# A change to a kernel

A Trainium2 kernel in raw Bass. Each change is traced through the code before it is run; then its result is given, and at the end why.

## The inputs

From the reference program:

~~~python
D_MODEL = 1024
BATCH = 1
SEQ = 512
DEPTH = 2
CHUNK = 64
N_MEM = 256
NORM_EPS = 1e-6
GROUP_NORM_EPS = 64e-5
A_HEAD_DIM = 128
A_WIDTH = D_MODEL // 2
A_HEADS = A_WIDTH // A_HEAD_DIM
CONV_WIDTH = 4
A_COLS = 4 * A_WIDTH + 2 * A_HEADS
B_HEAD_DIM = 64
B_WIDTH = D_MODEL // 2
B_HEADS = B_WIDTH // B_HEAD_DIM
B_DECAY_LORA = 64
B_ICLR_LORA = 64
B_GATE_LORA = 128
B_COLS = 3 * B_WIDTH + B_DECAY_LORA + B_ICLR_LORA + B_GATE_LORA
B_SPLIT_IDX = (B_WIDTH, 2 * B_WIDTH, 3 * B_WIDTH, 3 * B_WIDTH + B_DECAY_LORA,
               3 * B_WIDTH + B_DECAY_LORA + B_ICLR_LORA)
AB_COLS = A_COLS + B_COLS
MIX_WIDTH_AB = A_WIDTH + B_WIDTH
C_KEY_DIM = 128
C_HEADS = D_MODEL // C_KEY_DIM
C_VAL_DIM = D_MODEL // C_HEADS
C_KEY_WIDTH = C_HEADS * C_KEY_DIM
C_VAL_WIDTH = C_HEADS * C_VAL_DIM
C_COLS = 2 * C_KEY_WIDTH + 2 * C_VAL_WIDTH
XA_HEADS = 4
XA_HEAD_DIM = D_MODEL // XA_HEADS
N_GROUPS = 4
EXPERTS_PER_GROUP = 4
N_EXPERTS = N_GROUPS * EXPERTS_PER_GROUP
~~~

The reference program's inputs, by name, type and shape:

~~~text
x: float32 [1, 512, 1024]
mem: float32 [1, 256, 1024]
norm_mix: float32 [2, 1024]
norm_xattn: float32 [2, 1024]
norm_mem: float32 [2, 1024]
norm_ffn: float32 [2, 1024]
norm_final: float32 [1024]
ab_w_in: float32 [1, 1024, 3848]
ab_conv: float32 [1, 4, 1536]
ab_a_log: float32 [1, 4]
ab_dt_bias: float32 [1, 4]
ab_onorm: float32 [1, 128]
ab_shift_mu: float32 [1, 1792]
ab_w0: float32 [1, 512]
ab_w2: float32 [1, 64, 512]
ab_a0: float32 [1, 512]
ab_a2: float32 [1, 64, 512]
ab_g2: float32 [1, 128, 512]
ab_k_k: float32 [1, 512]
ab_k_a: float32 [1, 512]
ab_r_k: float32 [1, 8, 64]
ab_ln_w: float32 [1, 512]
ab_ln_b: float32 [1, 512]
ab_w_out: float32 [1, 1024, 1024]
c_w_in: float32 [1, 1024, 4096]
c_lb_param: float32 [2, 1024]
c_onorm: float32 [1, 128]
c_w_out: float32 [1, 1024, 1024]
xa_wq: float32 [2, 1024, 1024]
xa_wkv: float32 [2, 1024, 2048]
xa_wo: float32 [2, 1024, 1024]
moe_w_group: float32 [2, 1024, 4]
moe_b_group: float32 [2, 4]
moe_w_expert: float32 [2, 1024, 16]
moe_b_expert: float32 [2, 16]
moe_w1: float32 [2, 16, 1024, 256]
moe_w3: float32 [2, 16, 1024, 256]
moe_w2: float32 [2, 16, 256, 1024]
~~~

## The kernel

This version passes the check below. Parts that the changes do not touch are left out, as marked.

~~~python
from contextlib import ExitStack
import numpy as np
import concourse.bass as bass
from concourse import mybir
F32 = mybir.dt.float32
F32R = mybir.dt.float32r
I32 = mybir.dt.int32
ALU = mybir.AluOpType
ACT = mybir.ActivationFunctionType
AX = mybir.AxisListType
P = 128
D = 1024
# ... lines 13 to 18 left out
CHEADS = 8
# ... lines 20 to 42 left out
B_IN, B_AOUT, B_XA0, B_CIN = 0, 15, 19, 35
B_COUT, B_XA1 = 51, 55
NBLK = 71
SPLIT = [(B_IN, 15), (B_XA0 + 8, 8), (B_CIN, 16), (B_XA1 + 8, 8)]
BEFORE = {b: sum(n for f, n in SPLIT if f < first) + b - first for first, count in SPLIT for b in range(first, first + count)}
def build(nc, wst, moe13, moe2, par_d, con_d, x_d, mem_d, out_d, rows_d):
    ctx = ExitStack()
    with ctx:
# ... lines 51 to 53 left out
        def S(name):
            if name not in sems:
                sems[name] = ctx.enter_context(nc.semaphore(name))
            return sems[name]
# ... lines 58 to 65 left out
        proj = sb("proj", [P, 32, T])
# ... lines 67 to 106 left out
        def norm_act(act, step, k, src, n, ready=None):
# ... lines 108 to 148 left out
        def project_pe(pe, first, count, src, n, tokens_out=False):
            def body(i, b):
                w = ring[:, b % RING, :].rearrange("p (k n) -> p k n", k=DT)
                pe.wait_ge(S(f"weights{b % RING}"), (b // RING + 1 + i) * 16)
                for h in range(2):
                    bk = bank[(2 * b + h) % 4]
                    pe.wait_ge(S(f"tile_free{h}"), b + RING * i + 1)
# ... lines 156 to 186 left out
        def project_split_pe(pe, first, count, k):
            def body(i, b):
                wh, wl = (a[b % RING][:, :].rearrange("p (k n) -> p k n", k=DT) for a in (w_hi, w_lo))
                pe.wait_ge(S("w_split"), BEFORE[b] + RING * i + 1)
                for h in range(2):
                    bk = bank[(2 * b + h) % 4]
                    pe.wait_ge(S(f"tile_free{h}"), b + RING * i + 1)
# ... lines 194 to 202 left out
        def drain(eng, first, count, halves, write):
            last = max([f + n for f, n in SPLIT if f <= first < f + n] + [0])
            def body(i, b):
                for h in halves:
                    eng.wait_ge(S(f"tile_ready{h}"), b + RING * i + 1)
                    write(h, i, b, bank[(2 * b + h) % 4]).then_inc(S(f"tile_free{h}"), 1)
# ... lines 209 to 220 left out
        def drain_copies(act_or_dve, eng, first, count, half, buf, base, n):
# ... lines 222 to 226 left out
            drain(eng, first, count, [half], write)
        def drain_residual(dve, first, count=4, at=0):
# ... lines 229 to 232 left out
            dve.wait_ge(S("tile_free1"), 2 + first + count)
# ... lines 234 to 325 left out
        def delta_prep_dve(dve, step):
            dve.wait_ge(S("tile_free0"), 2 + N_A)
            dve.wait_ge(S("tile_free1"), 2 + N_A)
# ... lines 329 to 357 left out
        def delta_prep_act(act, step):
            act.wait_ge(S("tile_free0"), 2 + N_A)
            act.wait_ge(S("tile_free1"), 2 + N_A)
# ... lines 361 to 368 left out
            for i in range(N_IN - N_A):
                for j in (2 * i, 2 * i + 1):
                    if j < 12:
                        act.wait_ge(S("a_conv"), j + 1)
                        nc.scalar.activation(proj[:, j, :], W[j % 2], ACT.Silu).then_inc(S("a_silu"), 1)
                if i == 6:
                    for h in range(AH):
                        step(nc.scalar.activation(proj[:, 12 + h, :], proj[:, 12 + h, :], ACT.Silu))
# ... lines 377 to 815 left out
        def mixer0_dve(dve, step):
            delta_prep_dve(dve, step)
            dve.wait_ge(S("tile_free0"), 2 + N_IN)
            dve.wait_ge(S("tile_free1"), 2 + N_IN)
# ... lines 820 to 903 left out
        UN = 8
        UNITS = UN * CHEADS
        sbk = [bank[0], bank[1], bank[7]]
        def ended(u, after):
            h, r = divmod(u - after + 1, UN)
            return [h - 1] if r == 0 and 1 <= h <= CHEADS else []
        def halves(ap, s):
            return ap.rearrange("p (b x s) -> p b x s", x=2, s=s)
        def middle(ap, s):
            return halves(ap, s)[:, :, 0, s - 1:s].broadcast_to([P, T // (2 * s), s])
        lbv, oml = small[:, 200:208], small[:, 208:216]
        eC = small[:, 216:224].rearrange("p (a c) -> p a c", a=2)
        def hgrn_dve(dve, step):
            nc.vector.tensor_tensor(small[:, 192:200], par[:, PC["lb"]:PC["lb"] + 8], par[:, PC["lb"] + 8:PC["lb"] + 16],
                                    ALU.subtract).then_inc(S("c_lb"), 1)
            drain_copies("dve", dve, B_CIN, 8, 1, proj, 0, T)
            for i in range(8):
                for h in (2 * i, 2 * i + 1) if i < 4 else ():
                    f = proj[:, 8 + h, :]
                    dve.wait_ge(S("c_sig"), h + 1)
                    nc.vector.tensor_scalar(f, f, oml[:, h:h + 1], lbv[:, h:h + 1], ALU.mult, ALU.add).then_inc(S("c_f"), 1)
                for h in (2 * i - 8, 2 * i - 7) if i >= 4 else ():
                    g = proj[:, 8 + h, :]
                    dve.wait_ge(S("c_ln"), h + 1)
                    step(nc.vector.tensor_tensor_scan(g, reset, g, 0.0, ALU.mult, ALU.add))
                drain_copies("dve", dve, B_CIN + 8 + i, 1, 1, proj, 16 + 2 * i, T)
            dve.wait_ge(S("tile_free0"), 2 + B_COUT)
            dve.wait_ge(S("tile_free1"), 2 + B_COUT)
            for h in range(CHEADS):
                nc.vector.tensor_scalar(hT[:, h, :], W[h], oml[:, h:h + 1], None, ALU.mult).then_inc(S("c_f"), 1)
            dve.wait_ge(S("c_f"), 2 * CHEADS)
            def spread(u):
                h, li = divmod(u, UN)
                if li == 7:
                    return
                n, s = 7 * h + li, LEVELS[li]
                g = proj[:, 8 + h, :]
                if n >= 3:
                    dve.wait_ge(S("c_e"), n - 2)
                nc.vector.tensor_tensor(halves(Dt[n % 3], s)[:, :, 1, :], halves(g, s)[:, :, 1, :], middle(g, s),
                                        ALU.subtract).then_inc(S("c_d"), 1)
            def queries(u):
                h, li = divmod(u, UN)
                if li == 7:
                    return
                n, s = 7 * h + li, LEVELS[li]
                dve.wait_ge(S("c_e"), n + 1)
                if n >= 3:
                    dve.wait_ge(S("c_s"), u - 2 - (1 if li < 3 and h > 0 else 0))
                nc.vector.tensor_tensor(halves(Qs[n % 3], s)[:, :, 1, :], halves(proj[:, h, :], s)[:, :, 1, :],
                                        halves(Et[n % 3], s)[:, :, 1, :], ALU.mult).then_inc(S("c_q"), 1)
            def gather(u):
                h, li = divmod(u, UN)
                acc = chunks(ACC[h % 2])
                if li == 0:
                    if h >= 2:
                        dve.wait_ge(S("c_o"), h - 1)
                    step(nc.vector.memset(ACC[h % 2], 0.0))
                dve.wait_ge(S("c_s"), u + 1)
                m = lvl[li] if li < 7 else ident
                nc.vector.copy_predicated(acc, over4(m).bitcast(I32), chunks(sbk[u % 3][:, :])).then_inc(S("c_acc"), 1)
                dve.wait_ge(S("c_acc"), u + 1)
            def rest(h):
                g = proj[:, 8 + h, :]
                last = chunks(g)[:, :, P - 1:P].broadcast_to([P, CH, P])
                if h >= 2:
                    dve.wait_ge(S("c_turned"), h - 1)
                nc.vector.tensor_tensor(chunks(KD[h % 2]), last, chunks(g), ALU.subtract).then_inc(S("c_rest"), 1)
            def decayed_q(h):
                dve.wait_ge(S("c_tail_e"), h + 1)
                nc.vector.tensor_tensor(proj[:, h, :], proj[:, h, :], proj[:, 8 + h, :], ALU.mult).then_inc(S("c_qg"), 1)
            def states(h):
                dve.wait_ge(S("c_incr"), h + 1)
                if h >= 1:
                    dve.wait_ge(S("c_o"), h)
                st = chunks(St[h % 2])
                step(nc.vector.tensor_copy(st[:, 1, :], bank[4][:, 0:P]))
                step(nc.vector.scalar_tensor_tensor(out=st[:, 2, :], in0=st[:, 1, :], scalar=eC[:, h % 2, 1:2],
                                                    in1=bank[4][:, P:2 * P], op0=ALU.mult, op1=ALU.add))
                nc.vector.scalar_tensor_tensor(out=st[:, 3, :], in0=st[:, 2, :], scalar=eC[:, h % 2, 2:3],
                                               in1=bank[4][:, 2 * P:3 * P], op0=ALU.mult, op1=ALU.add).then_inc(S("c_state"), 1)
            def close(h):
                o = hT[:, h, :]
                dve.wait_ge(S("head_rstd"), h + 1 + 20)
                step(nc.vector.scalar_tensor_tensor(out=o, in0=o, scalar=pc("onC"), in1=rst, op0=ALU.mult, op1=ALU.mult))
# ... lines 989 to 995 stand in the diff
                    queries(u)
                if 0 <= u - 2 < UNITS:
                    gather(u - 2)
                for h in ended(u, 1):
# ... lines 1000 to 1008 stand in the diff
            act.wait_ge(S("c_lb"), 1)
            step(nc.scalar.activation(lbv, small[:, 192:200], ACT.Sigmoid, scale=-1.0))
            step(nc.scalar.activation(oml, small[:, 192:200], ACT.Sigmoid))
            drain_copies("act", act, B_CIN, 8, 0, proj, 0, T)
            act.wait_ge(S("tile_free1"), 2 + B_CIN + 8)
            for i in range(8):
                for h in (2 * i, 2 * i + 1) if i < 4 else ():
                    nc.scalar.activation(W[h], proj[:, 8 + h, :], ACT.Sigmoid, scale=-1.0).then_inc(S("c_sigk"), 1)
                    act.wait_ge(S("c_sigk"), h + 1)
                    nc.scalar.activation(proj[:, 8 + h, :], proj[:, 8 + h, :], ACT.Sigmoid).then_inc(S("c_sig"), 1)
                for h in (2 * i, 2 * i + 1) if i < 4 else ():
                    nc.scalar.activation(proj[:, h, :], proj[:, h, :], ACT.Silu).then_inc(S("c_silu"), 1)
# ... lines 1021 to 1026 stand in the diff
            def exps(u):
                h, li = divmod(u, UN)
                if li == 7:
                    return
                n = 7 * h + li
                act.wait_ge(S("c_d"), n + 1)
                act.wait_ge(S("c_dk"), n + 1)
                if n >= 3:
                    act.wait_ge(S("c_q"), n - 2)
                    act.wait_ge(S("c_k"), n - 2)
# ... lines 1037 to 1045 stand in the diff
                    act.wait_ge(S("c_rest"), h + 1)
                    step(nc.scalar.activation(KD[h % 2], KD[h % 2], ACT.Exp))
                    if h >= 2:
                        act.wait_ge(S("c_state"), h - 1)
                    step(nc.scalar.activation(eC[:, h % 2, :], proj[:, 8 + h, P - 1:T:P], ACT.Exp))
                    nc.scalar.activation(proj[:, 8 + h, :], proj[:, 8 + h, :], ACT.Exp).then_inc(S("c_tail_e"), 1)
                for h in ended(u, 4):
                    act.wait_ge(S("c_turned"), h + 1)
                    if h >= 1:
# ... lines 1055 to 1066 stand in the diff
                        act.wait_ge(S("c_done"), h)
                    nc.scalar.activation(rst, lnt, ACT.Exp, scale=-0.5).then_inc(S("head_rstd"), 1)
        def hgrn_pool(pool):
            pool.wait_ge(S("tile_free1"), 2 + B_COUT)
            nc.gpsimd.memset(X_keys, 0.0).then_inc(S("zero_set"), 1)
            pool.wait_ge(S("zero_set"), 2)
            def spread(u):
                h, li = divmod(u, UN)
                if u >= UNITS or li == 7:
                    return
                n, s, g = 7 * h + li, LEVELS[li], proj[:, 8 + h, :]
                if n >= 3:
                    pool.wait_ge(S("c_e"), n - 2)
                nc.gpsimd.tensor_tensor(halves(Dt[n % 3], s)[:, :, 0, :], middle(g, s), halves(g, s)[:, :, 0, :],
                                        ALU.subtract).then_inc(S("c_dk"), 1)
# ... lines 1082 to 1088 stand in the diff
                if u < UNITS and li < 7:
                    n, s = 7 * h + li, LEVELS[li]
                    pool.wait_ge(S("c_e"), n + 1)
                    if n >= 3:
                        pool.wait_ge(S("c_s"), u - 2 - (1 if li < 3 and h > 0 else 0))
                    nc.gpsimd.tensor_tensor(halves(Ks[n % 3], s)[:, :, 0, :], halves(hT[:, h, :], s)[:, :, 0, :],
                                            halves(Et[n % 3], s)[:, :, 0, :], ALU.mult).then_inc(S("c_k"), 1)
                for h in ended(u, 3):
                    pool.wait_ge(S("c_tail_e"), h + 1)
                    nc.gpsimd.tensor_tensor(KD[h % 2], KD[h % 2], hT[:, h, :], ALU.mult).then_inc(S("c_kd"), 1)
# ... lines 1099 to 1105 stand in the diff
                        pe.wait_ge(S("c_acc"), u - 2)
                    n = 7 * h + li
                    k, q = hT[:, h, :], proj[:, h, :]
                    if li < 7:
                        pe.wait_ge(S("c_q"), n + 1)
                        pe.wait_ge(S("c_k"), n + 1)
                        k, q = Ks[n % 3], Qs[n % 3]
                    for c in range(CH):
                        mm = nc.tensor.matmul(sbk[u % 3][:, c * P:c * P + P], chunks(k)[:, c, :], chunks(q)[:, c, :],
                                              start=True, stop=True)
                    mm.then_inc(S("c_s"), 1)
                for h in ended(u, 3):
                    if h > 0:
                        pe.wait_ge(S("c_tok"), h)
                    for c in range(CH):
                        nc.tensor.transpose(bank[3][:, c * P:c * P + P], chunks(proj[:, 16 + h, :])[:, c, :], ident)
                    pe.wait_ge(S("c_kd"), h + 1)
                    for c in range(CH):
                        mm = nc.tensor.transpose(bank[2][:, c * P:c * P + P], chunks(KD[h % 2])[:, c, :], ident)
                    mm.then_inc(S("c_turned"), 1)
                for h in ended(u, 5):
                    pe.wait_ge(S("c_tok"), h + 1)
                    if h > 0:
                        pe.wait_ge(S("c_state"), h)
                    for c in range(CH - 1):
# ... lines 1131 to 1137 stand in the diff
                    if h > 0:
                        pe.wait_ge(S("c_oset"), h)
                    for c in range(CH):
                        if c > 0:
                            nc.tensor.matmul(bank[5][:, c * P:c * P + P], chunks(St[h % 2])[:, c, :], chunks(proj[:, h, :])[:, c, :],
                                             start=True, stop=False)
# ... lines 1144 to 1150 stand in the diff
                    nc.tensor.matmul(bank[6][:, :], ones, sqt, start=True, stop=True).then_inc(S("head_summed"), 1)
        memn = proj[:, 24:32, :]
        PX = [work[:, 2 * i:2 * i + 2, :].rearrange("p a (t n) -> p (a t) n", n=M) for i in range(2)]
        PXT = W[4:6]
        mx = small[:, 224:232].rearrange("p (a t) -> p a t", a=2)
        sm = small[:, 232:240].rearrange("p (a t) -> p a t", a=2)
        XSC = (D // XH) ** -0.5
        def sbank(x):
            return [bank[4 + 2 * (x % 2) + i][:, :].rearrange("p (t n) -> p t n", n=M) for i in range(2)]
        def xattn_dve(dve, step, L):
            for x in range(XH):
                n = XH * L + x
                dve.wait_ge(S("x_scores"), n + 1)
                if x >= 1:
                    dve.wait_ge(S("x_probs"), n)
                for i in range(2):
                    step(nc.vector.tensor_reduce(mx[:, x % 2, 2 * i:2 * i + 2], sbank(x)[i], AX.X, ALU.max))
                nc.vector.tensor_scalar(mx[:, x % 2, :], mx[:, x % 2, :], -XSC, None, ALU.mult).then_inc(S("x_max"), 1)
                dve.wait_ge(S("x_exp"), n + 1)
                step(nc.vector.reciprocal(sm[:, x % 2, :], sm[:, x % 2, :]))
                for t in range(CH):
                    ins = nc.vector.tensor_scalar(PX[x % 2][:, t, :], PX[x % 2][:, t, :], sm[:, x % 2, t:t + 1], None, ALU.mult)
                ins.then_inc(S("x_probs"), 1)
                dve.wait_ge(S("x_turned"), n + 1)
                step(nc.vector.tensor_copy(PXT[0], bank[0][:, :]))
                nc.vector.tensor_copy(PXT[1], bank[1][:, :]).then_inc(S("x_pt"), 1)
        def xattn_act(act, step, L):
            def out(x):
                act.wait_ge(S("x_out"), XH * L + x + 1)
                step(nc.scalar.activation(hT[:, 2 * x, :], bank[2][:, :], ACT.Copy))
                step(nc.scalar.activation(hT[:, 2 * x + 1, :], bank[3][:, :], ACT.Copy))
                nc.scalar.activation(x_hi[:, 2 * x, :], bank[2][:, :], ACT.Copy).then_inc(S("x_high"), 1)
                nc.scalar.activation(x_hi[:, 2 * x + 1, :], bank[3][:, :], ACT.Copy).then_inc(S("x_high"), 1)
                act.wait_ge(S("x_high"), DT * (3 * L + 2) + 2 * x + 2)
                act.sem_inc(S("x_o"), 1)
            for x in range(XH):
                n = XH * L + x
                act.wait_ge(S("x_max"), n + 1)
                if x >= 2:
                    act.wait_ge(S("x_turned"), n - 1)
                for t in range(CH):
                    ins = nc.scalar.activation(PX[x % 2][:, t, :], sbank(x)[t // 2][:, t % 2, :], ACT.Exp, bias=mx[:, x % 2, t:t + 1],
                                               scale=XSC, accum_out=sm[:, x % 2, t:t + 1])
                    if t < CH - 1:
                        step(ins)
                ins.then_inc(S("x_exp"), 1)
                if x > 0:
                    out(x - 1)
            out(XH - 1)
        def xattn_pe(pe, L):
            first = B_XA0 if L == 0 else B_XA1
            pe.wait_ge(S("tile_free0"), 2 + first + 12)
            pe.wait_ge(S("tile_free1"), 2 + first + 12)
            def scores(x):
                if x >= 2:
                    pe.wait_ge(S("x_exp"), XH * L + x - 1)
                for t in range(CH):
                    for d in range(2):
                        mm = nc.tensor.matmul(sbank(x)[t // 2][:, t % 2, :], chunks(proj[:, 16 + 2 * x + d, :])[:, t, :],
                                              proj[:, 2 * x + d, 0:M], start=(d == 0), stop=(d == 1))
                mm.then_inc(S("x_scores"), 1)
            scores(0)
            for x in range(XH):
                n = XH * L + x
                if x + 1 < XH:
                    scores(x + 1)
                pe.wait_ge(S("x_probs"), n + 1)
                if x > 0:
                    pe.wait_ge(S("x_pt"), n)
                for m in range(2):
                    for t in range(CH):
                        mm = nc.tensor.transpose(bank[m][:, t * P:t * P + P], PX[x % 2][:, t, m * P:m * P + P], ident)
                mm.then_inc(S("x_turned"), 1)
                pe.wait_ge(S("x_pt"), n + 1)
                if x > 0:
                    pe.wait_ge(S("x_o"), n)
                for d in range(2):
                    for m in range(2):
                        mm = nc.tensor.matmul(bank[2 + d][:, :], proj[:, 8 + 2 * x + m, d * P:d * P + P], PXT[m],
                                              start=(m == 0), stop=(m == 1))
# ... lines 1231 to 1285 left out
        def moe_dve(dve, step, L):
# ... lines 1287 to 1363 left out
            if L == 0:
                split_weights_dve(dve, B_CIN)
# ... lines 1366 to 1374 left out
        def moe_act(act, step, L):
# ... lines 1376 to 1387 left out
            with act.Fori(0, turns) as i:
# ... lines 1389 to 1392 left out
                for u in range(2):
                    n = 2 * i + (base + u)
                    act.wait_ge(S("m_h"), n + 3)
                    nc.scalar.activation(hs[u], bank[2 + u][:, 0:FF], ACT.Silu).then_inc(S("m_silu"), 1)
# ... lines 1397 to 1408 left out
        def moe_pe(pe, L):
# ... lines 1410 to 1437 left out
            with pe.Fori(0, turns) as i:
# ... lines 1439 to 1447 left out
                def out_half(u, half):
                    for a in range(2):
                        mm = nc.tensor.matmul(ybank[u][half][:, :], hidT[u][:, a, :], w2e[u][:, a, half * T:half * T + T],
# ... lines 1451 to 1494 left out
        def moe_pool(pool, L):
# ... lines 1496 to 1510 left out
            if L == 0:
                split_weights_pool(pool, B_CIN, 2)
# ... lines 1513 to 1541 left out
        def _(sp):
# ... lines 1543 to 1568 left out
            load_blocks(B_CIN, 2)
            load_blocks(B_CIN + 2, 16)
            load_mem("c_done", CHEADS)
# ... lines 1572 to 1579 left out
        def _(act):
# ... lines 1581 to 1588 left out
            for L in range(2):
# ... lines 1590 to 1594 left out
                act.wait_ge(S("b_done") if L == 0 else S("c_done"), BT if L == 0 else CHEADS)
                act.wait_ge(S("mem_in"), 16 * (L + 1))
                norm_act(act, step, 4 * L + 1, memn, M)
                for h in range(2):
                    act.wait_ge(S(f"tile_free{h}"), 2 + fx)
# ... lines 1600 to 1606 left out
                act.wait_ge(S("tile_free1"), 2 + fx + 12)
                xattn_act(act, step, L)
                norm_act(act, step, 4 * L + 3, xT, T,
                         lambda t: act.wait_ge(S(f"tile_free{t % 2}"), 2 + fx + 12 + t // 2 + 1))
# ... lines 1611 to 1614 left out
        def _(pe):
# ... lines 1616 to 1623 left out
            for L in range(2):
                fx = first_xa[L]
                if L == 1:
                    project_split_pe(pe, B_CIN, 16, 3)
                    pe.wait_ge(S("tile_free0"), 2 + B_COUT)
                    pe.wait_ge(S("tile_free1"), 2 + B_COUT)
                    hgrn_pe(pe)
                    pe.wait_ge(S("c_done"), CHEADS)
# ... lines 1632 to 1648 left out
        def _(dve):
            step = Line(dve, "dve_order")
            dve.sem_inc(S("tile_free0"), 2)
            dve.sem_inc(S("tile_free1"), 2)
# ... lines 1653 to 1679 left out
        def _(pool):
# ... lines 1681 to 1694 left out
            for L in range(2):
                if L == 1:
                    split_stream_pool(pool, 3)
                    split_weights_pool(pool, B_CIN + 2, 14)
# ... lines 1699 to 1776 left out
~~~

## The check

Each version is built for the chip and then run in the instruction-level simulator with its race detector on. The run must end, and the outputs must be finite and agree with the reference within bounds. A version can fail by a data race, a semaphore race, a deadlock, NaN or inf, wrong values, a read of memory that it has not written, or a refusal by the build. The simulator fills memory that was never written with NaN and refuses most reads of bytes that still belong to an earlier tile. The race detector takes semaphore waits and drains, with what follows from them, as order. Queue order serves between TensorE's matmuls and transposes, except in the row-tile case below; on another engine it does not order a compute instruction's write after an earlier compute instruction's read, whatever the distance. It also counts as data races, when nothing orders them, two engines on one PSUM bank and 32-partition quadrant, reads included; two matmuls from different row tiles of one tiling mode into one bank and quadrant; and two Pool instructions in which different Q7 cores both read or both write the same 16 partitions, the cores being counted from each operand's start partition. A wait on an engine's compute instruction covers its earlier compute instructions. Most reads of SBUF or PSUM bytes last written under another tensor's name are refused, padding included.

## Change 1, to the kernel above

~~~diff
--- before.py
+++ after.py
@@ -989,7 +989,7 @@
                 nc.vector.tensor_tensor(o, o, proj[:, 24 + h, :], ALU.mult).then_inc(S("c_done"), 1)
             spread(0)
             spread(1)
-            for u in range(UNITS + 12):
+            for u in range(UNITS + 14):
                 if u + 2 < UNITS:
                     spread(u + 2)
                 if u < UNITS:
@@ -1000,9 +1000,9 @@
                     rest(h)
                 for h in ended(u, 3):
                     decayed_q(h)
-                for h in ended(u, 6):
+                for h in ended(u, 7):
                     states(h)
-                for h in ended(u, 11):
+                for h in ended(u, 13):
                     close(h)
             dve.wait_ge(S("c_done"), CHEADS)
         def hgrn_act(act, step):
@@ -1021,6 +1021,10 @@
                 for h in (2 * i - 8, 2 * i - 7) if i >= 4 else ():
                     act.wait_ge(S("c_f"), h + 1)
                     nc.scalar.activation(proj[:, 8 + h, :], proj[:, 8 + h, :], ACT.Ln).then_inc(S("c_ln"), 1)
+                for h in (2 * i - 10, 2 * i - 9) if i >= 5 else ():
+                    for half in range(2):
+                        act.wait_ge(S(f"tile_free{half}"), 2 + B_CIN + 8 + i)
+                    step(nc.scalar.activation(proj[:, 24 + h, :], proj[:, 24 + h, :], ACT.Silu))
                 drain_copies("act", act, B_CIN + 8 + i, 1, 0, proj, 16 + 2 * i, T)
             act.wait_ge(S("tile_free0"), 2 + B_COUT)
             act.wait_ge(S("tile_free1"), 2 + B_COUT)
@@ -1037,9 +1041,9 @@
                 nc.scalar.activation(Et[n % 3], Dt[n % 3], ACT.Exp).then_inc(S("c_e"), 1)
             exps(0)
             exps(1)
-            for h in range(CHEADS):
+            for h in (6, 7):
                 step(nc.scalar.activation(proj[:, 24 + h, :], proj[:, 24 + h, :], ACT.Silu))
-            for u in range(UNITS + 12):
+            for u in range(UNITS + 14):
                 if u + 2 < UNITS:
                     exps(u + 2)
                 for h in ended(u, 2):
@@ -1055,12 +1059,12 @@
                         act.wait_ge(S("c_o"), h)
                     step(nc.scalar.activation(KDT[h % 2], bank[2][:, :], ACT.Copy))
                     nc.scalar.activation(VTc[h % 2], bank[3][:, :], ACT.Copy).then_inc(S("c_tok"), 1)
-                for h in ended(u, 8):
+                for h in ended(u, 9):
                     act.wait_ge(S("c_o"), h + 1)
                     nc.scalar.activation(hT[:, h, :], bank[5][:, :], ACT.Copy).then_inc(S("c_oset"), 1)
                     act.wait_ge(S("c_oset"), h + 1)
                     nc.scalar.activation(sqt, hT[:, h, :], ACT.Square).then_inc(S("head_squared"), 1)
-                for h in ended(u, 10):
+                for h in ended(u, 11):
                     act.wait_ge(S("head_summed"), h + 1 + 20)
                     step(nc.scalar.activation(lnt, bank[6][:, :], ACT.Ln, bias=eps6, scale=1.0 / P))
                     if h > 0:
@@ -1082,7 +1086,7 @@
             pool.wait_ge(S("c_f"), 2 * CHEADS)
             spread(0)
             spread(1)
-            for u in range(UNITS + 12):
+            for u in range(UNITS + 14):
                 h, li = divmod(u, UN)
                 if u >= 1:
                     spread(u + 1)
@@ -1099,7 +1103,7 @@
         def hgrn_pe(pe):
             pe.wait_ge(S("c_silu"), CHEADS)
             pe.wait_ge(S("c_f"), 2 * CHEADS)
-            for u in range(UNITS + 12):
+            for u in range(UNITS + 14):
                 if u < UNITS:
                     h, li = divmod(u, UN)
                     if u >= 3:
@@ -1131,7 +1135,7 @@
                         mm = nc.tensor.matmul(bank[4][:, c * P:c * P + P], chunks(KDT[h % 2])[:, c, :], chunks(VTc[h % 2])[:, c, :],
                                               start=True, stop=True)
                     mm.then_inc(S("c_incr"), 1)
-                for h in ended(u, 7):
+                for h in ended(u, 8):
                     pe.wait_ge(S("c_state"), h + 1)
                     pe.wait_ge(S("c_qg"), h + 1)
                     pe.wait_ge(S("c_acc"), UN * (h + 1))
@@ -1144,7 +1148,7 @@
                         mm = nc.tensor.matmul(bank[5][:, c * P:c * P + P], chunks(VTc[h % 2])[:, c, :],
                                               chunks(ACC[h % 2])[:, c, :], start=(c == 0), stop=True)
                     mm.then_inc(S("c_o"), 1)
-                for h in ended(u, 9):
+                for h in ended(u, 10):
                     pe.wait_ge(S("head_squared"), h + 1 + 20)
                     if h > 0:
                         pe.wait_ge(S("head_rstd"), h + 20)
~~~

### Trace

1. Hunks in order.
   - DVE loop bound goes from `UNITS + 12` to `UNITS + 14`.
   - DVE `states` moves from `ended(u, 6)` to 7 (St, eC, bank[4], c_incr, c_o, c_state). `close` moves from 11 to 13 (hT, rst, proj 24+h, head_rstd, c_done).
   - ACT adds an in-place Silu on proj[:, 24+h] for i = 5..7, behind tile_free0 and tile_free1. The later Silu loop shrinks to `(6, 7)`, and the ACT bound goes to +14.
   - ACT bank[5] copy and Square move 8→9 (hT, sqt, c_o, c_oset, head_squared). Ln/Exp move 10→11 (bank[6], lnt, rst, head_summed, head_rstd, c_done).
   - Pool and PE bounds go to +14. PE output matmuls move 7→8 (bank[5], c_o). The ones matmul moves 9→10 (bank[6], head_summed).

2. Loop coverage. `ended(u, after)` yields head h at u = 8h + 7 + after.
   - h=0: states 14, PE output 15, ACT copy 16, PE sum 17, ACT rstd 18, close 20.
   - h=3: 38, 39, 40, 41, 42, 44.
   - h=7: 70, 71, 72, 73, 74, 76.
   - `range(78)` ends at 77, so close(7) at 76 runs and c_done reaches 8. On trip 77 `ended` gives nothing with `1 <= h <= CHEADS`, and the unit work is cut by `u < UNITS`, `u + 2 < UNITS`, `0 <= u - 2 < UNITS` and Pool's `u >= UNITS`. No index runs past head 7.

3. Does the early Silu read tiles that are already written? Block B_CIN+8+i lands in proj tiles 16+2i and 17+2i. Tile 24+h therefore comes from i' = 4 + h//2.
   - At i=5 the heads are 0 and 1, so i'=4 and the block is B_CIN+12 = 47.
   - Counter meaning: tile_free starts at 2 and gains one per block, so block b drained means 2+b+1. PE's `b + RING * i + 1` (i=0 outside a ring loop) is exactly the release of block b-2, which agrees.
   - Block 47 drained is 50. The new wait is 2+35+8+5 = 50.
   - i=6: heads 2 and 3, block 48, needed 51, waited 51. i=7: heads 4 and 5, block 49, needed 52, waited 52.
   - Heads 6 and 7 use block 50 and come after `2 + B_COUT` = 53 on both halves.
   Both halves are waited on, so ACT's own copy is covered as well as the DVE copy. All eight heads receive exactly one Silu.

4. Can that new wait close a cycle? ACT at i=5 needs DVE to have drained block 47 half 1, which is the end of DVE's i=4 trip. That trip waits `c_ln` up to 2. ACT issued Ln for heads 0 and 1 at its i=4, needing c_f 1 and 2, which DVE made at i=0.
   - ACT i=6 needs DVE i=5, whose c_ln 3 and 4 came at ACT i=5, ahead of its Silu. ACT i=7 needs DVE i=6 likewise, with c_ln 5 and 6.
   - PE's block 47 needs tile_free 48, that is block 45 drained, which both engines reach at i=2. ACT never waits there for a block whose half 0 it has still to drain.
   The bodies of `drain_copies` and the weight splitting are left out. The printed waits already form a strictly earlier chain.

5. Neighbours of the new Silu: Ln touches proj 8..15 and the following drain at i=5 writes tile 26, while the Silu touches 24 and 25. At i=7 the Silu covers 28 and 29, and the drain writes 30. Nothing is shared. The later reader is DVE `close`, which waits `head_rstd`, an ACT increment issued far after the Silu; that covers it. The operand is fp32 SBUF in and out with Silu, legal on ScalarE.

6. St, eC and bank[4] with states one unit later. States(h) is at DVE 8h+14.
   - It waits `c_incr` h+1 (PE 8h+12) and `c_o` h (PE 8h+7), both earlier units.
   - PE increment matmuls for h at 8h+12 wait `c_state` h, met at DVE 8h+6. That guards bank[4] against the read.
   - ACT rewrites eC[h%2] at 8h+9 behind `c_state` h-1, that is states(h-2) at DVE 8h-2. The eC two-slot reuse holds: h=2 is rewritten at ACT 25, states(0) is at 14.
   - DVE's write to St[h%2] after its own reads one head back is ordered through c_o, since PE waited `c_state` before its output.

7. PE output at 8h+15 and its buffers.
   - `c_state` h+1 comes from DVE 8h+14, `c_qg` from 8h+10, `c_acc` 8h+8 from gather at 8h+9, `c_oset` h from ACT 8h+8.
   - ACC[h%2] is cleared for h+2 at DVE 8h+18 behind `c_o` h+1. For h=0: output at PE unit 15, memset in DVE unit 18. Before reaching the output PE needs c_q of unit 15 and c_acc 13, both issued by DVE before 18. No cycle.
   - VTc and KDT are rewritten at ACT 8h+11 behind `c_o` h, that is output(h-1) at PE 8h+7. For h=1: ACT 19 against PE 15; PE 15 needs nothing from ACT past 15.

8. Is anything tight between ACT 8h+16 and PE 8h+15? ACT first runs exps(8h+18), needing c_d from DVE 8h+16 and c_dk from Pool 8h+17. DVE 8h+16 needs c_s of unit 8h+14 and c_e of unit 8h+16, the latter from ACT 8h+14. Pool's previous trip needs the same c_e and earlier c_s. None depends on the ACT copy in question, so the order is acyclic.

9. The norm chain: sqt, bank[6], lnt, rst. Queue order on ACT must not serve here for writes after reads.
   - Square(h) at ACT 8h+16 overwrites sqt. PE's read for h-1 is known finished because rstd(h-1) at ACT 8h+10 waited `head_summed`. Moving both by one keeps that order: h=1 Square at 24, rstd(0) at 18.
   - PE sum(h) at 8h+17 waits `head_squared` (ACT 8h+16) and `head_rstd` h+20 (ACT 8h+10), so bank[6] has been read.
   - lnt(h) waits `head_summed`, which followed that same head_rstd wait, so the earlier Exp has finished reading lnt.
   - rst(h) waits `c_done` h, made by close(h-1) at DVE 8h+12. ACT is at 8h+18, and close(h-1) needs only rstd(h-1) at ACT 8h+10. At h=7: ACT 74, close(6) at 68.
   - close(h) at 8h+20 waits rstd(h) at ACT 8h+18. It is the only reader of rst before the next overwrite, which its c_done gates.

10. Bank separation. The Trainium skill's PSUM page says any two engines on one bank and quadrant collide, reads included. Bank[5] is PE then ACT by c_o and c_oset; bank[6] by head_summed and head_rstd; bank[4] by c_incr and c_state; banks 2 and 3 by c_turned and c_tok, untouched. The score banks 0, 1, 7 keep `c_acc`. No bank changes partner. The hT tile overwritten by the ACT copy was last read by PE and Pool; PE's path waited c_kd before c_turned, so c_o covers both.

11. Weighing. Every moved stage kept its waits, and each producer still sits in an earlier unit than its consumer. The riskiest new access is ACT's early Silu on proj tiles that ACT and DVE write. It is closed by `act.wait_ge(S(f"tile_free{half}"), 2 + B_CIN + 8 + i)`, whose values 50, 51, 52 match blocks 47, 48, 49 drained. Values should be unchanged, since the arithmetic is only reordered. The forecast is a pass, with small doubt left for the omitted drain body.

Verdict before the run: it passes the check (chance of passing: 93 in 100).

### Result

The version passed the check.

## Why change 1 passed

A near version failed with a data race:

~~~text
RaceCondition: Single-core race (core 0)
READ(proj) without proper synchronization with prior op WRITE(proj) which is Activation instruction #489, but this READ is only synchronized with Activation instructions through #488.
Prior Instruction I-1621 : ACT Activation wait:S[tile_ready0]>=48 out=[dt.float32@proj_set+12288:[[16384, 128], [1, 512]]] in=[dt.float32@bank2_set:[[512, 128], [1, 512]], 0, 1, 0] func=ActivationFunctionType.Copy  update:S[tile_free0]++1
[cut]
~~~

From that version to this one:

~~~diff
--- before.py
+++ after.py
@@ -1023,5 +1023,6 @@
                     nc.scalar.activation(proj[:, 8 + h, :], proj[:, 8 + h, :], ACT.Ln).then_inc(S("c_ln"), 1)
                 for h in (2 * i - 10, 2 * i - 9) if i >= 5 else ():
-                    act.wait_ge(S("tile_free1"), 2 + B_CIN + 8 + i)
+                    for half in range(2):
+                        act.wait_ge(S(f"tile_free{half}"), 2 + B_CIN + 8 + i)
                     step(nc.scalar.activation(proj[:, 24 + h, :], proj[:, 24 + h, :], ACT.Silu))
                 drain_copies("act", act, B_CIN + 8 + i, 1, 0, proj, 16 + 2 * i, T)
~~~

The easiest place to break was the early in-place Silu on `proj[:, 24 + h, :]`. Heads 0 and 1 run at i=5, one trip after block 47 filled their tiles.

ACT itself copies half 0 and DVE copies half 1. The loop over both halves waits for `2 + B_CIN + 8 + i` = 50, and block 47 drained gives 2+47+1 = 50 on each counter. At i=6 and i=7 the waits are 51 and 52, matching blocks 48 and 49.

The near version waited on `tile_free1` alone, so it ordered only DVE's copy. Its message names an ACT Copy waiting `tile_ready0` >= 48, which is block 47 (47+1). It reads bank 2 ((2*47)%4 = 2) and writes at 12288 = 24*512, tile 24, with update `tile_free0`. The unordered READ is likely the Silu of head 0. It was synchronized with ACT only through #488, one short of #489.

The deciding rule comes from the message: issue order on ACT does not make an earlier ACT write visible to a later ACT read. Before the change every such Silu stood after the waits for `2 + B_COUT` = 53 on both halves, and those still protect heads 6 and 7.

On a chip. No chip run of this version is shown, and a pass in the simulator leaves that open.

The trace in hindsight. The forecast was right. Step 3 decided it: it matched 50, 51 and 52 to blocks 47, 48 and 49 and noted that ACT's own copy is covered. One detail is false, in step 7: "PE needs c_q of unit 15". Unit 15 has li = 7, so that trip waits no `c_q`; the last such wait is at unit 14 (n = 13, `c_q` 14). The conclusion stands, since `c_acc` 13 is right. Steps 3 and 4 rested on the left-out body of `drain_copies`; the near version's message confirms block 47, half 0, tile 24. The clean run settles the doubt over a deadlock or race in the simulator.

To carry over. When an in-place activation is moved close behind the copies that fill its tile, check that a wait or an explicit drain covers the copy that filled each tile it reads, including one that its own engine wrote.
